# A change to a kernel

A Trainium2 kernel in raw Bass. Each change is traced through the code before it is run; then its result is given, and at the end why.

## The inputs

From the reference program:

~~~python
D_MODEL = 1024
BATCH = 1
SEQ = 512
DEPTH = 1
N_META = 16
CHUNK = 128
PAD = CHUNK - N_META
RET_HEADS = 4
RET_DK = D_MODEL // RET_HEADS
RET_DV = 2 * RET_DK
SB_HEADS = D_MODEL // 64
SB_DH = 64
D_FF = -(-8 * D_MODEL // (3 * 256)) * 256
ROPE_BASE = 10000.0
NORM_EPS = 1e-6
GN_EPS = 1e-5
PROJ_SPLIT = (
    RET_HEADS * RET_DK,
    RET_HEADS * RET_DK,
    RET_HEADS * RET_DV,
    RET_HEADS * RET_DV,
    SB_HEADS * SB_DH,
    SB_HEADS * SB_DH,
    SB_HEADS * SB_DH,
    D_MODEL,
    D_MODEL,
)
PROJ_WIDTH = sum(PROJ_SPLIT)
HEAD_DIM = 64
MIX_WIDTH = D_MODEL
W_A = MIX_WIDTH // 2
W_B = MIX_WIDTH - W_A
N_HEADS_A = W_A // HEAD_DIM
N_HEADS_B = W_B // HEAD_DIM
CONV_A_WIDTH = 3
CONV_B_WIDTH = 31
IN_PROJ_WIDTH = 3 * W_A + 2 * W_B
D_FF_2 = ((8 * D_MODEL // 3 + 255) // 256) * 256
RMS_EPS = 1e-6
LN_EPS = 1e-5
_drawn_inputs = setup_inputs
def setup_inputs(seed=0):
    out = dict(first_inputs(seed))
    for name, value in second_inputs(seed + 1).items():
        if name != "x":
            out[name + "_2"] = value
    return out
def setup_inputs(seed=0):
    import zlib
    import numpy as np
    out = dict(_drawn_inputs(seed))
    spreads = {}
    factors = {'norm_mix_post': 2.669,
     'norm_ffn_pre': 2.716,
     'norm_ffn_post': 12.965,
     'conv_b_bias_2': 43.416,
     'ln_b_gain_2': 155.24,
     'ln_b_bias_2': 200.0,
     'pre_mix_norm_2': 4.566,
     'post_mix_norm_2': 15.38,
     'pre_ffn_norm_2': 3.675,
     'post_ffn_norm_2': 17.784,
     'meta_tokens_2': 2.678}
    for name, (base, spread) in spreads.items():
        noise = np.random.default_rng([zlib.crc32(name.encode()), seed]).standard_normal(out[name].shape)
        drawn = base * np.exp(spread * noise) if base else spread * noise
        out[name] = __import__('jax').numpy.asarray(drawn.astype(out[name].dtype))
    for name, factor in factors.items():
        out[name] = (out[name] * factor).astype(out[name].dtype)
    return out
~~~

## The kernel

This version passes the check below. Parts that the changes do not touch are left out, as marked.

~~~python
from contextlib import ExitStack
import numpy as np
import concourse.bass as bass
from concourse import mybir
F32 = mybir.dt.float32
F32R = mybir.dt.float32r
ACT = mybir.ActivationFunctionType
ALU = mybir.AluOpType
P = 128
D = 1024
DT = D // P
SEQ = 512
# ... lines 13 to 17 left out
UNIT = 2048
RET_HEADS, RET_DK, RET_DV = 4, 256, 512
# ... lines 20 to 99 left out
class Early:
# ... lines 101 to 103 left out
        self.order = len(earlier)
# ... lines 105 to 108 left out
    def add(self, k):
# ... lines 110 to 146 left out
class Steps:
    def __init__(self, sem, names):
        self.sem, self.names, self.n = sem, list(names), 0
        self.index = {x: k for k, x in enumerate(self.names)}
        assert len(self.index) == len(self.names)
    def at(self, name, i=0):
        return self.index[name] + 1 + len(self.names) * i
    def step(self, name):
        want = self.names[self.n % len(self.names)]
        assert name == want, (name, want)
        self.n += 1
        return self.sem, 1
def build(nc, units, xfm, meta2, consts, dec, vecs, out):
    ctx = ExitStack()
    def sb(name, shape, dt=F32, where=ctx, align=32):
        return where.enter_context(nc.sbuf_tensor(name, shape, dt, align_bytes=align))
# ... lines 163 to 168 left out
    acc = sb("acc", [P, DT, SEQ])
    w_raw = [sb(f"w_raw{n}", [P, UNIT]) for n in range(2)]
    w_hi = [sb(f"w_hi{n}", [P, UNIT], F32R) for n in range(2)]
    w_lo = [sb(f"w_lo{n}", [P, UNIT], F32R) for n in range(2)]
# ... lines 173 to 240 left out
    wx_raw = sb("wx_raw", [P, 3, UNIT // 4], where=raws)
# ... lines 242 to 246 left out
    ffns = ExitStack()
    M_hi = sb("M_hi", [P, 2, 2, SEQ], F32R, ffns, 512)
    M_lo = sb("M_lo", [P, 2, 2, SEQ], F32R, ffns, 512)
    silu_a = sb("silu_a", [P, 2, SEQ], F32, ffns)
    gate_in = sb("gate_in", [P, 2, SEQ], F32, ffns)
    h_sq = gate_in[:, 0, :]
    eps_v = sb("eps_v", [P, SEQ], F32, ffns)
    std_conv = silu_a[:, :, :].rearrange("p a b -> p (a b)")[:, 0:FULL]
    early = ExitStack()
    first_hi = [M_hi[:, :, :, :].rearrange("p a b c -> p (a b c)"), sb("first_hi", [P, UNIT], F32R, early)[:, :]]
    first_lo = [M_lo[:, :, :, :].rearrange("p a b c -> p (a b c)"), sb("first_lo", [P, UNIT], F32R, early)[:, :]]
    early.close()
    T_hi = sb("T_hi", [P, 3, DT // 2, HT], F32R, ffns, 256)
    T_lo = sb("T_lo", [P, 3, DT // 2, HT], F32R, ffns, 256)
    t_parts = ExitStack()
    t_raw = sb("t_raw", [P, 4, DT // 2, HT], F32, t_parts)
    t_parts.close()
    wx_hi = [sb(f"wx_hi{n}", [P, 3, UNIT // 4], F32R, ffns) for n in range(2)]
    wx_lo = [sb(f"wx_lo{n}", [P, 3, UNIT // 4], F32R, ffns) for n in range(2)]
    up_in = sb("up_in", [P, 2, SEQ], F32, ffns)
    T3_raw = up_in[:, :, :].rearrange("p a (b c) -> p (a b) c", b=2)
    ffns.close()
    conv_sig = sb("conv_sig", [P, 2, FULL])
    glu = sb("glu", [P, CT, TAPS_B - 1 - META + FULL])
    glu_val = sb("glu_val", [P, 2, FULL])
    c_in = sb("c_in", [P, 2, FULL])
    u_in = sb("u_in", [P, 2, FULL])
    b_in = sb("b_in", [P, 2, SEQ])
    c_sum = u_in[:, :, 0:SEQ]
    z = sb("z", [P, CT, SEQ])
    y2_hi = sb("y2_hi", [P, DT, SEQ], F32R, align=512)
    y2_lo = sb("y2_lo", [P, DT, SEQ], F32R, align=512)
    consts_in = sem("consts_in")
# ... lines 280 to 358 left out
    t_sums = Steps(sem("t_sums"), ["b12", "b11", "t1", "b22", "t3", "t2", "b21", "t4"])
    t_low = Steps(sem("t_low"), ["t1_lo", "t2_lo", "t4_lo", "t3_lo"])
    t_high = Steps(sem("t_high"), ["t1_hi", "t2_hi", "t4_hi", "t3_hi"])
    wx_first = Steps(sem("wx_first"), ["s3", "s1"])
    wx_second = Steps(sem("wx_second"), ["s2", "s4"])
    wx_hi_ready = sem("wx_hi_ready")
    wx_lo_ready = sem("wx_lo_ready")
    eps_ready = sem("eps_ready")
    eps_added = sem("eps_added")
    acc_zero = sem("acc_zero")
# ... lines 369 to 388 left out
    def index7(n, k, c):
        return 2 * (PAIRS7 * n + k - FIRST7) + c
# ... lines 391 to 411 left out
    def as_f32(ap):
        return ap.bitcast(F32)
# ... lines 414 to 427 left out
    def _(sync):
# ... lines 429 to 436 left out
        constant(acc[:, 0:2, :].rearrange("p a b -> p (a b)")[:, 0:N_CMAT * P], 1)
# ... lines 438 to 481 left out
        for n in range(2):
            sync.wait_ge(post_half, DT * Early(7).order + 4 * n + 4)
# ... lines 484 to 489 left out
    def _(pool):
        nc.gpsimd.memset(ones[:, :], 1.0).then_inc(ones_ready, 1)
        pool.wait_ge(x_lo_ready, DT)
        for r in range(2):
            other = slice(SB_DH * (1 - r), SB_DH * (2 - r))
            for n, x in enumerate((K_hi, K_lo)):
                if r or n:
                    pool.wait_ge(keys_padded, 2 * r + n)
                nc.gpsimd.memset(as_f32(x[other, :, r, :]), 0.0).then_inc(keys_padded, 1)
        for n, x in enumerate((VM_hi[MROWS:P, :, :], VM_lo[MROWS:P, :, :], m_hi[MROWS:P, :], m_lo[MROWS:P, :])):
            pool.wait_ge(keys_padded, 4 + n)
            nc.gpsimd.memset(as_f32(x), 0.0).then_inc(keys_padded, 1)
        pool.wait_ge(keys_padded, 8)
        pool.wait_ge(cmat_ready, 1)
        nc.gpsimd.memset(acc[:, :, :], 0.0).then_inc(memset_done, 1)
        pool.wait_ge(strip_free, START["head0"][1])
        nc.gpsimd.memset(ret[:, :, :], 0.0).then_inc(ret_zero, 1)
        for x in (RVM_hi, RVM_lo, SM_hi, SM_lo):
            nc.gpsimd.memset(as_f32(x[:, :]), 0.0).then_inc(ret_zero, 1)
        for n in range(2):
            if n:
                for u in range(*ADDED):
                    pool.wait_ge(w_neg_ready, u - ADDED[0] + 1)
                    pool.dma_start(as_f32(w_lo[u % 2][:, :]), w_raw[u % 2][:, :], accum_op=ALU.add)\
                        .then_inc(w_lo_added[u % 2], 16)
            pool.wait_ge(post_done, (2 * n + 1) * DT)
            gain = VEC["pre_ffn" + ("2" if n else "")]
            half = DT // 2
            def quarter(name, dst, below, late):
                rows = slice(half * below, half * (below + 1))
                of_rows = vec[:, gain + half * below:gain + half * (below + 1)].unsqueeze(2).broadcast_to([P, half, HT])
                nc.gpsimd.tensor_tensor(dst, h[:, rows, META + HT * late:META + HT * (late + 1)], of_rows, ALU.mult)\
                    .then_inc(*t_sums.step(name))
                pool.wait_ge(t_sums.sem, t_sums.at(name, n))
# ... lines 524 to 539 stand in the diff
                pool.wait_ge(w_loaded[slot], 16 * (at.loads(j) + 1))
                if not (type(idx) is int and idx == 0):
                    pool.wait_ge(wx_lo_ready, idx)
                nc.gpsimd.tensor_tensor(wx_raw[:, 1, :], q[:, 0, :], q[:, 2, :], ALU.add).then_inc(*wx_first.step("s3"))
                pool.wait_ge(wx_first.sem, wx_first.at("s3", idx))
# ... lines 545 to 552 stand in the diff
                k = 3 + 2 * i
                for j, (kk, c) in ((0, (1, 0)), (3, (1, 1)), (4, (2, 0)), (5, (2, 1))):
                    first_sums(at, j, index7(n, k + kk, c))
            loop(pool, 3, period)
            at = Place("ffn9" + tag)
            first_sums(at, 0, index7(n, FF_PAIRS - 1, 0))
            first_sums(at, 1, index7(n, FF_PAIRS - 1, 1))
    @block.tensor
    def _(pe):
        def mm3(dst, w2, x2, first, last, sig=None):
            nc.tensor.matmul(dst, w2[0], x2[0], start=first, stop=False, skip_group_check=True)
            nc.tensor.matmul(dst, w2[0], x2[1], start=False, stop=False, skip_group_check=True)
# ... lines 565 to 574 left out
        def take(at, s, after_wide=None):
# ... lines 576 to 579 left out
        def unit(at, j, s, kind, width, x, cs=None, ready=None, after_wide=False, together=2):
            weights_ready(at, j)
            w = [ring3(r[at.ring(j)], kind) for r in (w_hi, w_lo)]
            tiles = {"P": 8, "R": 4, "E": 4, "D": 2}[kind]
# ... lines 584 to 586 left out
            for group in groups:
                for c in group:
                    take(at, s + c, c if after_wide else None)
                for k in range(tiles):
                    if ready and group is groups[0]:
                        pe.wait_ge(*ready(k))
                    for c in group:
                        for n, (a, b) in enumerate(halves):
# ... lines 595 to 601 left out
        def seq_of(hi, lo):
            return lambda k, a, b: (hi[:, k, a - META:b - META], lo[:, k, a - META:b - META])
        def sums(n, width, ks=range(DT)):
# ... lines 605 to 607 left out
            for k in ks:
                pe.wait_ge(sq_done, DT * n + k + 1)
                for hf, (a, b) in enumerate(halves):
# ... lines 611 to 626 left out
            tiles = {"P": 8, "R": 4, "E": 4, "D": 2}[kind]
# ... lines 628 to 631 left out
        def half_sums(n, part):
            e, cols = Early(n), TOKENS[part]
            dst = psum[:, e.sums(part), 0:cols.stop - cols.start]
            if part == 0:
                pe.wait_ge(std_ready, 2 * n - 1)
                pe.wait_ge(sq_added, DT * n + e.first - 1)
                pe.wait_ge(sq_half_added, e.add(DT - 3))
# ... lines 639 to 651 left out
        def first_sums():
            for k, src in ((DT - 3, normed[:, 0, :]), (DT - 1, sq[:, (DT - 1) % 2, :])):
                pe.wait_ge(*((sq_done, DT) if k == DT - 1 else (sq_added, DT - 2)))
                for hf, (a, b) in enumerate(((0, HALF), (HALF, FULL))):
                    m = nc.tensor.matmul(psum[:, 6 + hf, 0:HALF], ones[:, :], src[:, a:b], start=k < DT - 1,
                                         stop=k == DT - 1, skip_group_check=True)
                m.then_inc(sq_added, 1)
# ... lines 659 to 663 left out
        first_sums()
        keep_warm(16)
        def split(hi, lo, *ix):
            return hi[ix], lo[ix]
        ALL = slice(None)
        def value_strip(at, j, s, half, meta):
# ... lines 670 to 672 left out
            parts = [(0, n * 256, split(X_hi, X_lo, ALL, ALL, slice(META + b * P, META + (b + 1) * P)))
                     for n, b in enumerate((2 * half, 2 * half + 1))]
# ... lines 675 to 688 left out
        def key_strip(at, j, s, ready=None, first=False):
# ... lines 690 to 692 left out
            for k in range(DT):
# ... lines 694 to 696 left out
                for n, (a, b) in enumerate(((0, HALF), (HALF, FULL))):
# ... lines 698 to 819 left out
        at = Place("quad_start")
# ... lines 821 to 832 left out
        at = Place("quad_end").four()
# ... lines 834 to 909 left out
        at = Place("head0")
# ... lines 911 to 1045 left out
        pe.wait_ge(std_half, 2 * Early(3).order + 1)
# ... lines 1047 to 1049 left out
        at = Place("conv_b")
# ... lines 1051 to 1070 left out
        at = Place("conv_a")
# ... lines 1072 to 1074 left out
        at = Place("w_out2_a").eight()
# ... lines 1076 to 1090 left out
        at = Place("w_out2_b").eight()
# ... lines 1092 to 1104 left out
    def _(act):
        def a(out_, in_, f, **kw):
            return nc.scalar.activation(out_, in_, f, **kw)
        def split_hi(at, j):
            act.wait_ge(w_loaded[at.ring(j)], 16 * (at.loads(j) + 1))
            u = at.unit(j)
            if type(u) is int and added(u + 2):
                a(w_lo[at.ring(j)][:, :], w_raw[at.ring(j)][:, :], ACT.Copy, scale=-1.0).then_inc(w_neg_ready, 1)
            a(place_of(at.unit(j) + 2, at.ring(j))[0], w_raw[at.ring(j)][:, :], ACT.Copy).then_inc(w_hi_ready, 1)
        def strips(at, s, n=1):
            act.wait_ge(strip_done, at.strip(s) + n)
        def norm(n, src, width, k_split=None, first=None):
# ... lines 1117 to 1137 left out
            a(dst, ps, ACT.Ln, scale=1.0 / D, bias=g_col(eps, 0)).then_inc(std_ready, 1)
            act.wait_ge(std_ready, 2 * n + 1)
            a(dst, dst, ACT.Exp, scale=-0.5).then_inc(std_ready, 1)
            if n % 4 == 2:
                a(eps_v[:, :], ps, ACT.Identity, scale=NORM_EPS / P, bias=g_col("eps_v", 0)).then_inc(eps_ready, 1)
            if k_split is not None:
                for k in range(DT):
                    act.wait_ge(norm_scaled, scaled(n) + k + 1)
                    a(X_hi[:, k, 0:width] if width == FULL else X_hi[:, k, META:FULL],
                      normed[:, k % 2, 0:width], ACT.Copy).then_inc(x_hi_ready, 1)
# ... lines 1148 to 1162 left out
        a(cmat[:, :, :].rearrange("p a b -> p (a b)"), acc[:, 0:2, :].rearrange("p a b -> p (a b)")[:, 0:N_CMAT * P],
          ACT.Copy).then_inc(cmat_ready, 1)
        H1, H0 = slice(SEQ, PACKED), slice(0, SEQ)
        def softplus(g):
# ... lines 1167 to 1170 left out
            for n, cols, ready in ((1, H1, "abs2"), (0, H0, "abs0")):
                act.wait_ge(hd_act.sem, hd_act.at(ready, g))
                a(sp[:, cols], sp[:, cols], ACT.Exp, scale=-1.0).then_inc(*hd_act.step(f"exp{n}"))
# ... lines 1174 to 1176 left out
            for n, cols, ready in ((1, H1, "sp2"), (0, H0, "sp0")):
                act.wait_ge(hd_dve.sem, hd_dve.at(ready, g))
                a(sp_hi[:, cols], sp[:, cols], ACT.Copy).then_inc(*hd_act.step(f"hi{n}"))
        def weights(g):
            act.wait_ge(hd_dve.sem, hd_dve.at("all3", g))
            a(sp_all_hi[:, :], sp[:, 0:SEQ], ACT.Copy).then_inc(*hd_act.step("all_hi"))
            for half, cols, parts in ((1, H1, (1, 2)), (0, H0, (0,))):
# ... lines 1184 to 1188 left out
                a(a_hi[:, cols], a_f[:, cols], ACT.Copy).then_inc(*hd_act.step(f"a_hi{half}"))
        def meta_softplus(p):
# ... lines 1191 to 1193 left out
            a(m_f[0:MROWS, :], m_f[0:MROWS, :], ACT.Exp, scale=-1.0).then_inc(*mk_act.step("m_exp"))
# ... lines 1195 to 1197 left out
            a(m_hi[0:MROWS, :], m_f[0:MROWS, :], ACT.Copy).then_inc(*mk_act.step("m_hi"))
        def meta_weights(p):
# ... lines 1200 to 1202 left out
            a(m_hi[0:MROWS, :], m_f[0:MROWS, :], ACT.Copy).then_inc(*mk_act.step("am_hi"))
# ... lines 1204 to 1209 left out
        def query_hi(t, at, s):
            strips(at, s)
            a(Q_hi[:, t, :], psum[:, at.bank(s), :], ACT.Copy, scale=SB_DH ** -0.5).then_inc(*qk_act.step("Q_hi"))
        def value_hi(at, half):
# ... lines 1214 to 1217 left out
            if half == 0:
                act.wait_ge(strip_free, at.strip(0) + 1)
                a(VM_hi[0:MROWS, :, :], VM[0:MROWS, :, :], ACT.Copy).then_inc(*v_act.step("VM_hi"))
        def y_hi(t, p):
            act.wait_ge(y_out, p + 1)
            a(Y_hi[:, t, :], Y[:, :], ACT.Copy).then_inc(y_hi_ready, 1)
# ... lines 1224 to 1255 left out
        at = Place("quad_start")
        act.wait_ge(x_lo_ready, DT)
        a(XM[:, :, 0:2 * META].rearrange("p k (r m) -> p k r m", r=2),
          as_f32(X_lo[:, :, 0:META]).unsqueeze(2).broadcast_to([P, DT, 2, META]), ACT.Copy).then_inc(quad_ready, 1)
        a(XM[:, :, 2 * META:3 * META], as_f32(X_hi[:, :, 0:META]), ACT.Copy).then_inc(quad_ready, 1)
# ... lines 1261 to 1263 left out
        for x in (V_hi, V_lo):
            a(x[:, :, 1, :], ones[:, 0:SB_DH].unsqueeze(1).broadcast_to([P, 2 * BLOCKS, SB_DH]), ACT.Copy,
              scale=0.0).then_inc(quad_ready, 1)
# ... lines 1267 to 1273 left out
        at = Place("quad_end")
# ... lines 1275 to 1290 left out
        def turned_hi(x, hi, width, i):
            for t in range(2):
                act.wait_ge(t_dve.sem, t_dve.at(f"{x}_r{t + 1}", i))
                a(hi[:, t, :], turned[:, t, 0:width], ACT.Copy).then_inc(*t_act.step(f"R{x.upper()}_hi{t}"))
# ... lines 1295 to 1297 left out
        def head_body(at, i, has_next):
            act.wait_ge(r_dve.sem, r_dve.at("S3", i))
            a(S_hi[:, :], S_f[:, :], ACT.Copy).then_inc(*r_act.step("S_hi"))
            act.wait_ge(r_dve.sem, r_dve.at("SM", i))
            a(SM_hi[0:2 * META, :], SM_f, ACT.Copy).then_inc(*r_act.step("SM_hi"))
            act.wait_ge(r_pe.sem, r_pe.at("v_half", i))
            split_hi(at, 0)
            for b in range(BLOCKS):
                strips(at, b)
                a(VZ_hi[:, b, :], psum[:, b, :], ACT.Copy).then_inc(*r_act.step(f"V_hi{b}"))
            act.wait_ge(r_pe.sem, r_pe.at("v_meta", i))
            a(RVM_hi[0:2 * META, :], psum[0:2 * META, 7, :], ACT.Copy).then_inc(*r_act.step("VM_hi"))
# ... lines 1310 to 1338 left out
            a(r_std[:, :], psum[:, 5, :], ACT.Ln, scale=1.0 / RET_DV, bias=g_col("gn_eps", 0))\
                .then_inc(*r_act.step("ln"))
            act.wait_ge(r_act.sem, r_act.at("ln", i))
            a(r_std[:, :], r_std[:, :], ACT.Exp, scale=-0.5).then_inc(*r_act.step("std"))
            for e in range(4):
                act.wait_ge(r_dve.sem, r_dve.at(f"z{e}", i))
                a(VZ_hi[:, e, :], RY[:, e, :], ACT.Copy).then_inc(*r_act.step(f"z_hi{e}"))
# ... lines 1346 to 1357 left out
        at = Place("head0")
# ... lines 1359 to 1366 left out
        at = Place("head_out")
        for k in range(DT):
            act.wait_ge(mixed, k + 1)
            a(X_hi[:, k, META:FULL], acc[:, k, :], ACT.Copy).then_inc(m_split_hi, 1)
            if k % 4 == 3:
                split_hi(at, k // 4)
        def full_square(n, k, at):
# ... lines 1374 to 1376 left out
            a(sq[:, k % 2, 0:SEQ] if k else sq_sum, acc[:, k, :], ACT.Square).then_inc(sq_done, 1)
        def half_square(n, k, part, at):
# ... lines 1379 to 1383 left out
            if part == 0 and k - 2 >= e.first:
                act.wait_ge(sq_half_added, e.add(k - 2))
            elif k > 2:
                act.wait_ge(sq_added, DT * n + k - 2)
            a(sq[:, k % 2, cols], acc[:, k, cols], ACT.Square).then_inc(sq_done if part else sq_half, 1)
        def half_std(n, part):
# ... lines 1390 to 1392 left out
            else:
                act.wait_ge(sum_half, e.order + 1)
                act.wait_ge(norm_scaled, scaled(n))
            ready, before = (std_ready, 2 * n) if part else (std_half, 2 * e.order)
            eps = "no_eps" if n % 4 == 3 else "norm_eps"
            a(std[:, cols], psum[:, e.sums(part), 0:cols.stop - cols.start], ACT.Ln, scale=1.0 / D, bias=g_col(eps, 0))\
                .then_inc(ready, 1)
            act.wait_ge(ready, before + 1)
            a(std[:, cols], std[:, cols], ACT.Exp, scale=-0.5).then_inc(ready, 1)
        def x_hi_of(n, k, part, gain):
            c0, c1 = COLUMNS[part]
            act.wait_ge(*((post_done, DT * (n // 2) + k + 1) if part else (post_half, DT * Early(n).order + k + 1)))
            a(X_hi[:, k, c0:c1], h[:, k, c0:c1], ACT.Copy, scale=g_col(gain, k))\
                .then_inc(x_hi_ready if part else x_hi_half, 1)
        at = Place("w_out")
# ... lines 1408 to 1430 left out
        def ffn(tag, n):
            def sigmoids(at, s, i):
                for c in range(2):
                    act.wait_ge(strip_free, at.strip(s + c) + 1)
                    a(silu_a[:, c, :], gate_in[:, c, :], ACT.Sigmoid).then_inc(*f_act.step(f"sig{c}"))
            def hidden(i, dst):
                act.wait_ge(f_dve.sem, f_dve.at("prod", i))
                a(dst, silu_a[:, :, :], ACT.Copy).then_inc(*f_act.step("M_hi"))
            def slot(n):
                return M_hi[:, n % 2, :, :]
            def sums_hi(at, j, idx):
# ... lines 1442 to 1454 stand in the diff
                split_hi(at, 1)
                gate(at, 4, 2, lambda: hidden(base + 1, slot(1)))
                strips(at, 6)
                split_hi(at, 2)
                downs(at, 2, -2)
            def takes(at, s, idx, dst, between=None):
                r1 = psum[:, at.bank(s), 0:HT]
                act.wait_ge(c7_pe.sem, c7_pe.at("P6", idx))
                a(dst[:, 0, 0:HT], r1, ACT.Copy).then_inc(*c7_act.step("a"))
                if between:
                    between()
                strips(at, s)
                act.wait_ge(c7_dve.sem, c7_dve.at("u2", idx))
                a(dst[:, 0, 0:HT], r1, ACT.Copy).then_inc(strip_free, 1)
            def gate(at, s, k, between):
                act.wait_ge(f_dve.sem, f_dve.at("act1", base + k - 1))
                takes(at, s, index7(n, k, 0), gate_in, between)
# ... lines 1472 to 1475 left out
            def downs(at, k, s):
                gated(k)
                strips(at, s + 12)
                sums_hi(at, 3, index7(n, k, 1))
                split_hi(at, 3)
                strips(at, s + 16)
                sums_hi(at, 4, index7(n, k + 1, 0))
                split_hi(at, 4)
                takes(at, s + 17, index7(n, k, 1), up_in)
            def pair_and_gate(at, k, up_next, down_next):
                strips(at, -1)
                sums_hi(at, -1, index7(n, k, 1))
# ... lines 1488 to 1490 left out
                sums_hi(at, 0, index7(n, k + 1, 0))
                split_hi(at, 0)
                takes(at, 3, index7(n, k, 1), up_in, lambda: gated(k))
# ... lines 1494 to 1496 left out
                else:
                    sums_hi(at, 1, index7(n, k + 1, 1))
# ... lines 1499 to 1505 left out
            def final(at, k):
                pair_and_gate(at, k, 0, False)
                takes(at, 9, index7(n, k + 1, 1), up_in, lambda: gated(k + 1))
                strips(at, 11)
                split_hi(at, 3)
                hidden(base + k + 1, last_hidden(wx_hi, at.ring(0)))
# ... lines 1512 to 1537 left out
        at = Place("ffn_end")
        act.wait_ge(w_loaded[at.ring(0)], 16 * (at.loads(0) + 1))
        a(w_lo[at.ring(0)][:, :], w_raw[at.ring(0)][:, :], ACT.Copy, scale=-1.0).then_inc(w_neg_ready, 1)
        def pre_square(k, part):
            a_, b_ = (HALF, FULL) if part else (0, HALF)
            act.wait_ge(*((post_done, DT + k + 1) if part else (post_half, DT * Early(3).order + k + 1)))
# ... lines 1544 to 1548 left out
        def pre_std(part):
# ... lines 1550 to 1552 left out
            a(std_conv[:, cols], psum[:, 6 + part, 0:HALF], ACT.Ln, scale=1.0 / D, bias=g_col("norm_eps", 0))\
                .then_inc(ready, 1)
            act.wait_ge(ready, earlier + 1)
            a(std_conv[:, cols], std_conv[:, cols], ACT.Exp, scale=-0.5).then_inc(ready, 1)
        def conv_hi(k, part):
            cols = slice(HALF, FULL) if part else slice(0, HALF)
            act.wait_ge(*((norm_scaled, scaled(4) + k + 1) if part else (scaled_pre, k + 1)))
            a(X_hi[:, k, cols], normed[:, k % 2, cols], ACT.Copy).then_inc(x_hi_ready if part else x_hi_pre, 1)
# ... lines 1561 to 1570 left out
        a(place_of(at.unit(0) + 2, at.ring(0))[0], w_raw[at.ring(0)][:, :], ACT.Copy).then_inc(w_hi_ready, 1)
# ... lines 1572 to 1580 left out
        at = Place("conv_b")
        def take(at, s, n, f, dst, free=None):
# ... lines 1583 to 1590 left out
        for t in range(CT):
            if t >= 2:
                act.wait_ge(c_dve.sem, c_dve.at(f"glu{t - 2}"))
            for n, (f, dst) in enumerate(((ACT.Sigmoid, conv_sig), (ACT.Copy, glu_val))):
# ... lines 1595 to 1597 left out
        at = Place("conv_a")
        for half in range(2):
            for j, (dst, n, free) in enumerate(((c_in, FULL, (y2_ready, 2)), (u_in, FULL, (y2_ready, 2)), (b_in, SEQ, (y2_ready, 2)))):
                take(at, 6 * half + 2 * j, n, ACT.Copy, dst, free if half else None)
                if j < 2:
                    split_hi(at, 3 * half + j)
            for t in (2 * half, 2 * half + 1):
                act.wait_ge(c_dve.sem, c_dve.at(f"ya{t}"))
                a(y2_hi[:, t, :], c_in[:, t % 2, 0:SEQ], ACT.Copy).then_inc(*c_act.step(f"y_hi{t}"))
            split_hi(at, 3 * half + 2)
        at = Place("w_out2_a").eight()
        def first_half(ms):
            for m in ms:
                strips(at, m)
                a(acc[:, m, :], strip_view(at.bank(m), SEQ), ACT.Copy).then_inc(strip_free, 1)
# ... lines 1613 to 1620 left out
        a(std[:, 0:SEQ], psum[:, VAR_BANK, :], ACT.Ln, scale=1.0 / WB, bias=g_col("ln_eps", 0)).then_inc(*c_act.step("ln"))
        act.wait_ge(c_act.sem, c_act.at("ln"))
        a(std[:, 0:SEQ], std[:, 0:SEQ], ACT.Exp, scale=-0.5).then_inc(*c_act.step("std"))
        use("sigmoid")
        def z_hi(t):
            act.wait_ge(c_dve.sem, c_dve.at(f"yb{t}"))
            a(y2_hi[:, CT + t, :], z[:, t, :], ACT.Copy).then_inc(*c_act.step(f"zhi{t}"))
# ... lines 1628 to 1638 left out
        at = Place("w_out2_b")
# ... lines 1640 to 1667 left out
    def _(dve):
        v = nc.vector
        def split_lo(at, j):
            dve.wait_ge(w_hi_ready, at.unit(j) + 3)
            hi, lo = place_of(at.unit(j) + 2, at.ring(j))
            v.tensor_tensor(lo, w_raw[at.ring(j)][:, :], as_f32(hi), ALU.subtract).then_inc(w_lo_ready, 1)
        def strips(at, s, n=1):
# ... lines 1675 to 1684 left out
        def stt(out_, in0, scalar, in1, op0, op1):
            return v.scalar_tensor_tensor(out=out_, in0=in0, scalar=scalar, in1=in1, op0=op0, op1=op1)
        def norm_split(n, s, width, gain):
            dve.wait_ge(std_ready, 2 * n + 2)
            cols = slice(0, FULL) if width == FULL else slice(META, FULL)
            def lo(k):
                dve.wait_ge(x_hi_ready, DT * s + k + 1)
                v.tensor_tensor(X_lo[:, k, cols], normed[:, k % 2, 0:width], as_f32(X_hi[:, k, cols]),
                                ALU.subtract).then_inc(x_lo_ready, 1)
            for k in range(DT):
                if k >= 2:
                    dve.wait_ge(x_lo_ready, DT * s + k - 1)
                stt(normed[:, k % 2, 0:width], h[:, k, cols], g_col(gain, k), std[:, 0:width],
                    ALU.mult, ALU.mult).then_inc(norm_scaled, 1)
# ... lines 1699 to 1701 left out
        def norm_add(n, p, gain, then=None):
            dve.wait_ge(std_ready, 2 * n + 2)
            for k in range(DT):
                stt(normed[:, k % 2, 0:SEQ], acc[:, k, :], g_col(gain, k), std[:, 0:SEQ],
                    ALU.mult, ALU.mult).then_inc(norm_scaled, 1)
# ... lines 1707 to 1718 left out
        def add_squares(n, k):
# ... lines 1720 to 1723 left out
            v.tensor_tensor(dst, dst, sq[:, k % 2, 0:SEQ if n else FULL], ALU.add).then_inc(sq_added, 1)
        def add_half_squares(n, k, part):
# ... lines 1726 to 1730 left out
            if part == 0 and k > e.first:
                dve.wait_ge(sq_half_added, e.add(k - 1))
# ... lines 1733 to 1736 left out
        def half_strip(n, at, k, part, copy=False):
# ... lines 1738 to 1749 left out
        def add_halves(n, gain, part, then, ks=range(DT)):
            e, cols, (c0, c1) = Early(n), TOKENS[part], COLUMNS[part]
            done, before = (norm_scaled, scaled(n)) if part else (scaled_half, DT * e.order)
            dve.wait_ge(*((std_ready, 2 * n + 2) if part else (std_half, 2 * e.order + 2)))
# ... lines 1754 to 1765 left out
        def split_half(n, gain, k, part):
# ... lines 1767 to 1769 left out
            stt(X_lo[:, k, c0:c1], h[:, k, c0:c1], g_col(gain, k), as_f32(X_hi[:, k, c0:c1]),
                ALU.mult, ALU.subtract).then_inc(x_lo_ready if part else x_lo_half, 1)
# ... lines 1772 to 1804 left out
        def softplus(g, first=None, between=None, then=None):
# ... lines 1806 to 1815 left out
            for n, cols in ((1, slice(SEQ, PACKED)), (0, slice(0, SEQ))):
                dve.wait_ge(hd_act.sem, hd_act.at(f"hi{n}", g))
# ... lines 1818 to 1821 left out
            for b in range(1, BLOCKS):
                dve.wait_ge(hd_dve.sem, hd_dve.at(f"all{b - 1}" if b > 1 else "sp_lo0", g))
                v.tensor_tensor(sp[:, b * P:SEQ], sp[:, b * P:SEQ], sp[:, KEY_OFF[b]:KEY_OFF[b] + KEY_LEN[b]],
                                ALU.add).then_inc(*hd_dve.step(f"all{b}"))
# ... lines 1826 to 1833 left out
        def meta_softplus(p):
            dve.wait_ge(mk_act.sem, mk_act.at("m_ln", p))
            stt(m_f[0:MROWS, :], psum[0:MROWS, 7, :], 0.0, m_f[0:MROWS, :], ALU.max, ALU.add).then_inc(*mk_dve.step("m_sp"))
            dve.wait_ge(mk_act.sem, mk_act.at("m_hi", p))
            v.tensor_tensor(m_lo[0:MROWS, :], m_f[0:MROWS, :], as_f32(m_hi[0:MROWS, :]), ALU.subtract).then_inc(*mk_dve.step("m_lo"))
        def meta_weights(p):
            dve.wait_ge(mk_act.sem, mk_act.at("am_hi", p))
            v.tensor_tensor(m_lo[0:MROWS, :], m_f[0:MROWS, :], as_f32(m_hi[0:MROWS, :]), ALU.subtract).then_inc(*mk_dve.step("am_lo"))
# ... lines 1842 to 1846 left out
        def y_lo(t, p):
            dve.wait_ge(y_hi_ready, p + 1)
            v.tensor_tensor(Y_lo[:, t, :], Y[:, :], as_f32(Y_hi[:, t, :]), ALU.subtract).then_inc(y_lo_ready, 1)
# ... lines 1850 to 1860 left out
        def meta_keys_of(t, at, s):
# ... lines 1862 to 1865 left out
            v.tensor_copy(KM_lo[:, :].rearrange("p (h r m) -> p h r m", h=2, r=2),
                          as_f32(K_lo[:, t, :, 0:META]).unsqueeze(1).broadcast_to(twice)).then_inc(km_ready, 1)
# ... lines 1868 to 1890 left out
        def add_up(dst, at, s, ms, norm=None):
            for n, m in enumerate(ms):
# ... lines 1893 to 1895 left out
                if norm and m == 1 and norm % 4 == 3:
                    dve.wait_ge(sq_done, DT * norm + 1)
                    dve.wait_ge(eps_ready, norm // 4 + 1)
                    v.tensor_tensor(sq_sum, sq_sum, eps_v[:, :], ALU.add).then_inc(eps_added, 1)
# ... lines 1900 to 1958 left out
        at = Place("quad_start")
# ... lines 1960 to 1971 left out
        at = Place("quad_end").four()
# ... lines 1973 to 1994 left out
        def second_tile(x, s, width, at, i, hi, lo):
# ... lines 1996 to 2001 left out
            v.tensor_tensor(fold(spare[1]), strip_view(at.bank(s), width), cos, ALU.mult).then_inc(strip_free, 1)
# ... lines 2003 to 2019 left out
        def head_body(at, i, has_next):
            dve.wait_ge(r_pe.sem, r_pe.at("scores", i))
            dve.wait_ge(decay_loaded, 16 * (i + 1))
            for b in range(BLOCKS):
                v.tensor_tensor(S_f[:, KEY_OFF[b]:KEY_OFF[b] + KEY_LEN[b]],
                                psum[:, 4 + KEY_BANK[b], KEY_COL[b]:KEY_COL[b] + KEY_LEN[b]],
                                decay[:, 0, 0:KEY_LEN[b]], ALU.mult).then_inc(*r_dve.step(f"S{b}"))
# ... lines 2027 to 2029 left out
            v.tensor_tensor(S_lo[:, :], S_f[:, :], as_f32(S_hi[:, :]), ALU.subtract).then_inc(*r_dve.step("S_lo"))
# ... lines 2031 to 2034 left out
            for b in range(BLOCKS):
                dve.wait_ge(r_act.sem, r_act.at(f"V_hi{b}", i))
                v.tensor_tensor(VZ_lo[:, b, :], psum[:, b, :], as_f32(VZ_hi[:, b, :]), ALU.subtract).then_inc(strip_free, 1)
# ... lines 2038 to 2041 left out
            for e in range(4):
                dve.wait_ge(r_act.sem, r_act.at(f"g_sig{e}", i))
                v.tensor_tensor(silu_g[:, e, :], silu_g[:, e, :], strip_view(at.bank(4 + e), SEQ), ALU.mult)\
# ... lines 2045 to 2050 left out
            for e in range(1, 4):
                dve.wait_ge(r_dve.sem, r_dve.at(f"y{e}" if e == 1 else f"ys{e - 1}", i))
                v.tensor_tensor(S_f[:, 0:SEQ], RY[:, 0, :] if e == 1 else S_f[:, 0:SEQ], RY[:, e, :],
                                ALU.add).then_inc(*r_dve.step(f"ys{e}"))
            dve.wait_ge(r_pe.sem, r_pe.at("mean", i))
            for e in range(4):
                stt(RY[:, e, :], psum[:, 4, :], -1.0 / RET_DV, RY[:, e, :], ALU.mult, ALU.add)\
# ... lines 2058 to 2061 left out
            for e in range(1, 4):
# ... lines 2063 to 2065 left out
                v.tensor_tensor(squares[0], squares[0], squares[e], ALU.add).then_inc(*r_dve.step(f"sqs{e}"))
            v.tensor_tensor(RY[:, :, :], RY[:, :, :], silu_g[:, :, :], ALU.mult).then_inc(*r_dve.step("yg"))
# ... lines 2068 to 2077 left out
            def z_lo(e):
                dve.wait_ge(r_act.sem, r_act.at(f"z_hi{e}", i))
                v.tensor_tensor(VZ_lo[:, e, :], RY[:, e, :], as_f32(VZ_hi[:, e, :]), ALU.subtract)\
                    .then_inc(*r_dve.step(f"z_lo{e}"))
            for e in range(4):
                v.tensor_tensor(RY[:, e, :], RY[:, e, :], r_std[:, :], ALU.mult).then_inc(*r_dve.step(f"z{e}"))
# ... lines 2084 to 2094 left out
            else:
                for n in range(3):
                    ms = range(3 * n, min(3 * n + 3, DT))
                    for m in ms:
                        dve.wait_ge(strip_free, at.strip(8 + m) + 1)
                        v.tensor_tensor(ret[:, m, :], ret[:, m, :], gate[:, m, 0:SEQ], ALU.mult)\
                            .then_inc(gate_used, 1)
                    for m in ms:
                        dve.wait_ge(gate_used, DT + m + 1)
                        v.tensor_tensor(acc[:, m, :], acc[:, m, :], ret[:, m, :], ALU.add).then_inc(premixed, 1)
                    split_lo(at, 5 + n)
        at = Place("head0")
# ... lines 2107 to 2115 left out
        gates("gate_b", lambda m, gate: v.tensor_tensor(acc[:, m, :], acc[:, m, :], gate, ALU.mult)
# ... lines 2117 to 2121 left out
        at = Place("head_out").four()
        def mixed_lo(m):
            dve.wait_ge(m_split_hi, m + 1)
            v.tensor_tensor(X_lo[:, m, META:FULL], acc[:, m, :], as_f32(X_hi[:, m, META:FULL]), ALU.subtract)\
                .then_inc(m_split_lo, 1)
        for m in range(DT):
            strips(at, m)
            dve.wait_ge(premixed, m + 1)
            v.tensor_tensor(ret[:, m, :], strip_view(at.bank(m), SEQ), gate[:, m, 0:SEQ], ALU.mult)\
# ... lines 2131 to 2134 left out
            v.tensor_tensor(acc[:, m, :], acc[:, m, :], ret[:, m, :], ALU.add).then_inc(mixed, 1)
# ... lines 2136 to 2138 left out
        def out_product(phase, n):
            at = Place(phase).four()
            for m in range(6):
                strips(at, m)
                v.tensor_copy(acc[:, m, :], strip_view(at.bank(m), SEQ)).then_inc(strip_free, 1)
# ... lines 2144 to 2155 left out
        def ffn(tag, n):
            def gates_in(at, s):
                for c in range(2):
                    strips(at, s + c)
                    v.tensor_tensor(gate_in[:, c, :], strip_view(at.bank(s + c), SEQ), std[:, 0:SEQ], ALU.mult)\
                        .then_inc(strip_free, 1)
            def gates(i):
                for c in range(2):
                    dve.wait_ge(f_act.sem, f_act.at(f"sig{c}", i))
                    v.tensor_tensor(silu_a[:, c, :], silu_a[:, c, :], gate_in[:, c, :], ALU.mult)\
                        .then_inc(*f_dve.step(f"act{c}"))
            def ups(at, s, i):
                for c in range(2):
                    strips(at, s + c)
                    dve.wait_ge(f_dve.sem, f_dve.at(f"act{c}", i))
                    v.tensor_tensor(silu_a[:, c, :], silu_a[:, c, :], strip_view(at.bank(s + c), SEQ), ALU.mult)\
# ... lines 2172 to 2174 left out
            def hidden_lo(i, hi, lo):
                dve.wait_ge(f_act.sem, f_act.at("M_hi", i))
                v.tensor_tensor(lo, silu_a[:, :, :], as_f32(hi), ALU.subtract).then_inc(*f_dve.step("M_lo"))
            def slot(n):
                return M_hi[:, n % 2, :, :], M_lo[:, n % 2, :, :]
            def sums_of(at, j, idx):
                q = quarters(w_raw[at.ring(j)])
                dve.wait_ge(wx_first.sem, wx_first.at("s1", idx))
                v.tensor_tensor(wx_raw[:, 0, :], q[:, 0, :], q[:, 2, :], ALU.add).then_inc(*wx_second.step("s2"))
                dve.wait_ge(wx_second.sem, wx_second.at("s2", idx))
                v.tensor_tensor(wx_raw[:, 2, :], q[:, 1, :], wx_raw[:, 0, :], ALU.add).then_inc(*wx_second.step("s4"))
            def sums_lo(at, j, idx):
                dve.wait_ge(wx_hi_ready, idx + 1)
                v.tensor_tensor(wx_lo[at.ring(j)][:, :, :], wx_raw[:, :, :], as_f32(wx_hi[at.ring(j)][:, :, :]), ALU.subtract)\
                    .then_inc(wx_lo_ready, 1)
            def add_down(at, s, ms):
                add_up(acc, at, s + ms[0], ms)
            def token_lo(t, name, scale):
                dve.wait_ge(t_high.sem, t_high.at(f"{name}_hi", n))
                stt(T_lo[:, t, :, :], t_raw[:, t + 1, :, :], scale, as_f32(T_hi[:, t, :, :]), ALU.mult, ALU.subtract)\
# ... lines 2195 to 2207 stand in the diff
                chain(at, 4, index7(n, 2, 0), gate_in)
                split_lo(at, 1)
                corner22(at, 4, index7(n, 2, 0), gate_in)
                hidden_lo(base + 1, *slot(1))
                gate_corners(at, 4, 2)
                dve.wait_ge(acc_zero, n + 1)
                downs(at, 2, -2)
            def chain(at, s, idx, dst):
                dve.wait_ge(c7_act.sem, c7_act.at("a", idx))
                v.tensor_tensor(dst[:, 0, HT:SEQ], dst[:, 0, 0:HT], psum[:, at.bank(s), HT:SEQ], ALU.add)\
                    .then_inc(*c7_dve.step("u2"))
                dve.wait_ge(c7_pe.sem, c7_pe.at("P7", idx))
                dve.wait_ge(c7_dve.sem, c7_dve.at("u2", idx))
                v.tensor_tensor(dst[:, 1, HT:SEQ], dst[:, 0, HT:SEQ], psum[:, at.bank(s + 1), 0:HT], ALU.add)\
                    .then_inc(*c7_dve.step("u3"))
            def corner22(at, s, idx, dst):
                dve.wait_ge(c7_pe.sem, c7_pe.at("P5", idx))
                dve.wait_ge(c7_dve.sem, c7_dve.at("u3", idx))
                stt(dst[:, 1, HT:SEQ], psum[:, at.bank(s + 2), 0:HT], -1.0, dst[:, 1, HT:SEQ], ALU.mult, ALU.subtract)\
                    .then_inc(*c7_dve.step("c22"))
            def corner21(at, s, dst):
                strips(at, s + 1)
                dve.wait_ge(strip_free, at.strip(s) + 1)
                stt(dst[:, 1, 0:HT], psum[:, at.bank(s + 1), 0:HT], -1.0, dst[:, 0, HT:SEQ], ALU.mult, ALU.subtract)\
                    .then_inc(strip_free, 1)
            def corner12(at, s, dst):
                strips(at, s + 2)
                dve.wait_ge(strip_free, at.strip(s + 1) + 1)
                v.tensor_tensor(dst[:, 0, HT:SEQ], dst[:, 0, HT:SEQ], psum[:, at.bank(s + 2), 0:HT], ALU.add)\
                    .then_inc(strip_free, 1)
            def deviate(at, s, k, c):
                dve.wait_ge(strip_free, at.strip(s + 2 - c) + 1)
                if c:
                    dve.wait_ge(c7_dve.sem, c7_dve.at("c22", index7(n, k, 0)))
                v.tensor_tensor(gate_in[:, c, :], gate_in[:, c, :], std[:, 0:SEQ], ALU.mult)\
                    .then_inc(*g_dve.step(f"g{c}"))
            def gated(k):
                for c in (1, 0):
                    dve.wait_ge(f_act.sem, f_act.at(f"sig{1 - c}", base + k))
                    v.tensor_tensor(silu_a[:, c, :], silu_a[:, c, :], gate_in[:, c, :], ALU.mult)\
# ... lines 2248 to 2253 left out
            def prod(at, s, k):
# ... lines 2255 to 2257 left out
                dve.wait_ge(c7_dve.sem, c7_dve.at("c22", index7(n, k, 1)))
                dve.wait_ge(f_dve.sem, f_dve.at("act1", base + k))
                v.tensor_tensor(silu_a[:, :, :], silu_a[:, :, :], up_in[:, :, :], ALU.mult)\
                    .then_inc(*f_dve.step("prod"))
            def pair_and_gate(at, k, up_next, down_next):
                g, u, g2 = index7(n, k, 0), index7(n, k, 1), index7(n, k + 1, 0)
# ... lines 2264 to 2275 left out
                if not down_next:
                    sums_of(at, 1, index7(n, k + 1, 1))
                prod(at, 3, k)
                if not down_next:
                    sums_lo(at, 1, index7(n, k + 1, 1))
# ... lines 2281 to 2285 left out
            def downs(at, k, s):
                u, g = index7(n, k, 1), index7(n, k + 1, 0)
# ... lines 2288 to 2301 left out
                sums_of(at, 5, index7(n, k + 1, 1))
# ... lines 2303 to 2306 left out
            def final(at, k):
                u2 = index7(n, k + 1, 1)
# ... lines 2309 to 2315 left out
                hidden_lo(base + k + 1, *(last_hidden(x, at.ring(0)) for x in (wx_hi, wx_lo)))
# ... lines 2317 to 2332 left out
            add_up(acc, at, 0, range(2), post)
# ... lines 2334 to 2345 left out
        def conv_split(part, ks):
            cols = slice(HALF, FULL) if part else slice(0, HALF)
            done = norm_scaled if part else scaled_pre
            hi, lo, earlier = (x_hi_ready, x_lo_ready, 2 * DT) if part else (x_hi_pre, x_lo_pre, 0)
            dve.wait_ge(*((std_ready, 10) if part else (std_pre, 2)))
            for k in range(ks.start, ks.stop + 1):
                if ks.start + 1 < k < ks.stop:
                    dve.wait_ge(lo, earlier + k - 1)
                if k < ks.stop:
                    stt(normed[:, k % 2, cols], h[:, k, cols], g_col("pre_mix2", k), std_conv[:, cols], ALU.mult, ALU.mult)\
                        .then_inc(done, 1)
                if k > ks.start:
                    dve.wait_ge(hi, earlier + k)
                    v.tensor_tensor(X_lo[:, k - 1, cols], normed[:, (k - 1) % 2, cols], as_f32(X_hi[:, k - 1, cols]),
                                    ALU.subtract).then_inc(lo, 1)
        add_halves(3, "post_ffn", 0, lambda k: None)
        add_halves(3, "post_ffn", 1, lambda k: None, range(4))
        dve.wait_ge(post_half, DT * (Early(3).order + 1))
# ... lines 2364 to 2452 left out
        for t in range(CT):
            stt(z[:, t, :], psum[:, MEAN_BANK, :], -1.0 / WB, z[:, t, :], ALU.mult, ALU.add).then_inc(*c_dve.step(f"zc{t}"))
# ... lines 2455 to 2458 left out
        for t in range(CT):
            v.tensor_tensor(z[:, t, :], z[:, t, :], std[:, 0:SEQ], ALU.mult).then_inc(*c_dve.step(f"zn{t}"))
# ... lines 2461 to 2472 left out
        at = Place("w_out2_b").eight()
# ... lines 2474 to 2506 left out
def constants():
# ... lines 2508 to 2526 left out
    scale = RET_DK ** -0.5
# ... lines 2528 to 2620 left out
~~~

## The check

Each version is built for the chip and then run in the instruction-level simulator with its race detector on. The run must end, and the outputs must be finite and agree with the reference within bounds. A version can fail by a data race, a semaphore race, a deadlock, NaN or inf, wrong values, a read of memory that it has not written, or a refusal by the build. The simulator fills memory that was never written with NaN and refuses most reads of bytes that still belong to an earlier tile.

## Change 1, to the kernel above

~~~diff
--- before.py
+++ after.py
@@ -524,16 +524,6 @@
             def joined(name, dst, a, b, op):
                 nc.gpsimd.tensor_tensor(dst, a, b, op).then_inc(*t_sums.step(name))
                 pool.wait_ge(t_sums.sem, t_sums.at(name, n))
-            b12, t1, t2, t4 = (t_raw[:, x, :, :] for x in range(4))
-            quarter("b12", b12, 0, 1)
-            quarter("b11", t1, 0, 0)
-            joined("t1", t1, t1, b12, ALU.subtract)
-            quarter("b22", t2, 1, 1)
-            joined("t3", T3_raw, t2, b12, ALU.subtract)
-            joined("t2", t2, t2, t1, ALU.add)
-            quarter("b21", t4, 1, 0)
-            joined("t4", t4, t4, t2, ALU.subtract)
-            nc.gpsimd.memset(acc[:, :, :], 0.0).then_inc(acc_zero, 1)
             def first_sums(at, j, idx):
                 slot = at.ring(j)
                 q = quarters(w_raw[slot])
@@ -545,8 +535,19 @@
                 nc.gpsimd.tensor_tensor(q[:, 2, :], q[:, 2, :], q[:, 3, :], ALU.add).then_inc(*wx_first.step("s1"))
             tag = "_2" if n else ""
             at = Place("ffn1" + tag)
+            b12, t1, t2, t4 = (t_raw[:, x, :, :] for x in range(4))
+            quarter("b12", b12, 0, 1)
+            quarter("b11", t1, 0, 0)
+            joined("t1", t1, t1, b12, ALU.subtract)
+            quarter("b22", t2, 1, 1)
+            joined("t3", T3_raw, t2, b12, ALU.subtract)
+            joined("t2", t2, t2, t1, ALU.add)
             pool.wait_ge(std_ready, 2 * (4 * n + 2) + 2)
-            for j, (k, c) in ((0, (2, 0)), (3, (2, 1)), (4, (3, 0)), (5, (3, 1))):
+            first_sums(at, 0, index7(n, 2, 0))
+            quarter("b21", t4, 1, 0)
+            joined("t4", t4, t4, t2, ALU.subtract)
+            nc.gpsimd.memset(acc[:, :, :], 0.0).then_inc(acc_zero, 1)
+            for j, (k, c) in ((3, (2, 1)), (4, (3, 0)), (5, (3, 1))):
                 first_sums(at, j, index7(n, k, c))
             def period(i):
                 at = Place("ffn" + tag, i, 6, 20, 2)
@@ -1442,13 +1443,16 @@
                 act.wait_ge(wx_second.sem, wx_second.at("s4", idx))
                 a(wx_hi[at.ring(j)][:, :, :], wx_raw[:, :, :], ACT.Copy).then_inc(wx_hi_ready, 1)
             def wholes(at):
-                for t, (name, scale) in enumerate((("t1", 1.0), ("t2", -1.0), ("t4", -1.0))):
+                def token_hi(t, name, scale):
                     act.wait_ge(t_sums.sem, t_sums.at(name, n))
                     a(T_hi[:, t, :, :], t_raw[:, t + 1, :, :], ACT.Copy, scale=scale).then_inc(*t_high.step(f"{name}_hi"))
+                token_hi(0, "t1", 1.0)
+                token_hi(1, "t2", -1.0)
                 sigmoids(at, 0, base + 1)
                 strips(at, 1)
                 sums_hi(at, 0, index7(n, 2, 0))
                 split_hi(at, 0)
+                token_hi(2, "t4", -1.0)
                 strips(at, 3)
                 act.wait_ge(t_sums.sem, t_sums.at("t3", n))
                 a(late_half(X_hi), T3_raw, ACT.Copy).then_inc(*t_high.step("t3_hi"))
@@ -2195,13 +2199,14 @@
                     .then_inc(*t_low.step(f"{name}_lo"))
             def wholes(at):
                 hidden_lo(base, *slot(0))
-                for t, (name, scale) in enumerate((("t1", 1.0), ("t2", -1.0), ("t4", -1.0))):
-                    token_lo(t, name, scale)
+                token_lo(0, "t1", 1.0)
+                token_lo(1, "t2", -1.0)
                 gates_in(at, 0)
                 sums_of(at, 0, index7(n, 2, 0))
                 gates(base + 1)
                 sums_lo(at, 0, index7(n, 2, 0))
                 split_lo(at, 0)
+                token_lo(2, "t4", -1.0)
                 dve.wait_ge(t_high.sem, t_high.at("t3_hi", n))
                 v.tensor_tensor(late_half(X_lo), T3_raw, as_f32(late_half(X_hi)), ALU.subtract).then_inc(*t_low.step("t3_lo"))
                 ups(at, 2, base + 1)
~~~

### Trace

1. The hunks in order.
 - Pool, first hunk: the eight `t_sums` steps and the `acc` memset (`acc_zero`) leave their place ahead of `first_sums`.
 - Pool, second hunk: b12, b11, t1, b22, t3, t2 now stand before the `std_ready` wait. Then come `first_sums(at, 0, ...)` (`w_raw`, `wx_raw`, `wx_first`), b21, t4 and the memset. The loop keeps j = 3, 4, 5.
 - ACT: the loop over `t_raw[:, 1..3]` into `T_hi` becomes `token_hi`. t1 and t2 stay in front; t4 moves behind `sums_hi(at, 0, ...)` and `split_hi(at, 0)`.
 - DVE: `token_lo(2, "t4", -1.0)` moves behind `sums_of`, `sums_lo` and `split_lo`.

2. Step counters. `t_sums` is built with the names b12, b11, t1, b22, t3, t2, b21, t4, and the new Pool order calls `step` in exactly that order, since `first_sums` steps only `wx_first`. For n=0, t4 is count 8; for n=1 it is 16. `t_high` and `t_low` are t1, t2, t4, t3, and the new order on ACT and DVE still has t4 before t3. `wx_first` still alternates s3, s1, with j=0 first. Every `assert name == want` holds.

3. Can the new order deadlock? Pool reaches `first_sums(at, 0)` after t2 and `std_ready` 2*(4n+2)+2, which is 6 for n=0 and 14 for n=1. Then it needs `w_loaded[slot]` and, for a nonzero index, `wx_lo_ready` of earlier units. It waits on no t4 result. ACT's `sums_hi` waits for s4, s4 for s2, and s2 for s1, which Pool gives before b21. ACT's `token_hi(2)` waits for t4, which Pool gives after s1 with only its own `t_sums` waits between. DVE's `token_lo(2)` waits for `t4_hi`. The printed waits form no cycle.

4. The `acc` memset now follows the `std_ready` wait. Its consumer waits with `dve.wait_ge(acc_zero, n + 1)` before `downs`, still after it. The memset being later frees nothing early. That closes.

5. Operands: the moved instructions are unchanged `tensor_tensor`, `memset`, `activation` and `scalar_tensor_tensor` forms over SBUF. No new buffer is added, so legality and space are unchanged.

6. Where does `t_raw` live? It is opened in `t_parts` after `T_lo`, and `t_parts.close()` follows at once. Then `wx_hi0`, `wx_hi1`, `wx_lo0`, `wx_lo1` and `up_in` are opened in `ffns`. With released space reused from the same start, some of them share bytes with `t_raw`. Sizes per partition with HT = 256 (SEQ 512 in two halves) and DT // 2 = 4: each quarter of `t_raw` is 4*256*4 = 4096 bytes. Offsets from the start:
 - b12 0 to 4096, t1 4096 to 8192, t2 8192 to 12288, t4 12288 to 16384.
 - Each `wx` tensor is 3*512*4 = 6144 bytes: `wx_hi0` 0 to 6144, `wx_hi1` 6144 to 12288, `wx_lo0` 12288 to 18432, `wx_lo1` 18432 to 24576.
 - `up_in`, and with it `T3_raw`, starts at 24576, outside `t_raw`.
 This also explains why t3 goes to `T3_raw` and may be read late, while t1, t2 and t4 were all consumed before the first `wx` write.

7. Did the old order protect these bytes? ACT ran `token_hi` for t4 before `sums_hi`, and Pool had finished t4 before that through `act.wait_ge(t_sums.sem, ...)`. DVE ran `token_lo` for t4 before `sums_of` and `sums_lo`. So every `t_raw` access preceded the `wx_hi` and `wx_lo` writes. The change moves t4 past them.

8. Which slot is `at.ring(0)` for `ffn1`? The body of `Place` is left out, but the lists have two entries, so both are traced.
 Ring 0: `sums_hi` writes `wx_hi0`, bytes 0 to 6144, over b12 and half of t1. Pool's last use of those is the t2 join, before s1; ACT's and DVE's token work on t1 precedes s4. That part is ordered. Then `sums_lo` writes `wx_lo0`, 12288 to 18432, waiting only for `wx_hi_ready`, idx + 1. Meanwhile Pool, after s1, runs `quarter("b21", t4, 1, 0)` and `joined("t4", ...)` on 12288 to 16384. Does anything order the two? `wx_hi_ready` follows s4, s2 and s1, and b21 comes after s1 on Pool. DVE has no `t4` wait until `token_lo(2)`, later than `sums_lo`. Unordered write against write. ACT's `token_hi(2)` also reads t4 while DVE may write `wx_lo0`; it follows `sums_hi` and `split_hi` without waiting for `wx_lo_ready`.

9. Ring 1: `sums_hi` writes `wx_hi1`, 6144 to 12288, which contains all of t2. Pool's `joined("t4", t4, t4, t2, ALU.subtract)` reads t2 after b21. The ACT write waits for s4 only, and that chain reaches back to s1, issued before b21 and t4. Could ACT's earlier `strips(at, 1)` or `sigmoids` order it through PE? For PE to depend on `t4` through `t_high`/`t_low` t4, which ACT and DVE issue only after `sums_hi` and `sums_lo`, would be a cycle. `acc_zero` is printed only as a DVE wait before `downs`. So Pool's read of t2 races with ACT's write. In this case `wx_lo1` misses t4.

10. Program order does not rescue this: the Trainium skill's architecture page states that engines have independent instruction streams and synchronize only through semaphores, so unsynced access to the same memory is a hazard.

11. Remaining places. `w_raw` for j=0 is altered in place by `first_sums` (`q[:, 2]`), and `sums_of` reads it after s1 as before. `late_half(X_hi)` still waits for t3 and for `strips(at, 3)`. b21 reads `h` and `vec`; no printed line writes `h` in this stretch.

12. Weighing. Counters, waits and operands hold. The shared bytes do not: on ring 0 `wx_lo0` and t4 collide, on ring 1 `wx_hi1` and t2 collide, and neither pair has a semaphore between them. Wrong values could follow, but the unordered pair is met first by the race detector. The assumption carried is that the closed stack's bytes are reused from the same start, which the layout of the names strongly indicates. The forecast is a data race in the first feed-forward block.

Verdict before the run: it fails with a data race (chance of passing: 5 in 100).

### Result

The version failed with a data race.

~~~text
RaceCondition: Single-core race (core 0)
WRITE(wx_lo0) without proper synchronization with prior op READ(t_raw) which is Activation instruction #592, but this WRITE is only synchronized with Activation instructions through #590.
Prior Instruction I-10589 : ACT Activation wait:S[t_sums]>=8 out=[dt.float32r@T_hi_set+2048:[[3072, 128], [1, 1024]]] in=[dt.float32@t_raw_set+3072:[[4096, 128], [1, 1024]], 0, -1, 0] func=ActivationFunctionType.Copy  update:S[t_high]++1
Current Instruction I-13017 : DVE TensorTensor wait:S[wx_hi_ready]>=1 out=[dt.float32r@wx_lo0_set:[[1536, 128], [1, 1536]]] in=[dt.float32@wx_raw_set:[[1536, 128], [1, 1536]], dt.float32@wx_hi0_set:[[1536, 128], [1, 1536]]] op=AluOpType.subtract  update:S[wx_lo_ready]++1
~~~

## Trying a fix

Step 8 found it: DVE's `sums_lo` writes `wx_lo0`, unordered against the ACT read of t4 (`t_sums` >= 8) in `t_raw`. Keeping the early unit requires t4, and t2 until Pool's join, outside that unit's `wx` slots, on ring 1 too (step 9).

~~~diff
--- before.py
+++ after.py
@@ -260,6 +260,8 @@
     T_lo = sb("T_lo", [P, 3, DT // 2, HT], F32R, ffns, 256)
     t_parts = ExitStack()
-    t_raw = sb("t_raw", [P, 4, DT // 2, HT], F32, t_parts)
+    t_raw = sb("t_raw", [P, 6, DT // 2, HT], F32, t_parts)
     t_parts.close()
+    def t_places(r):
+        return [t_raw[:, x, :, :] for x in (4, 1, 2 - 2 * r, 5 - 2 * r)]
     wx_hi = [sb(f"wx_hi{n}", [P, 3, UNIT // 4], F32R, ffns) for n in range(2)]
     wx_lo = [sb(f"wx_lo{n}", [P, 3, UNIT // 4], F32R, ffns) for n in range(2)]
@@ -536,5 +538,5 @@
             tag = "_2" if n else ""
             at = Place("ffn1" + tag)
-            b12, t1, t2, t4 = (t_raw[:, x, :, :] for x in range(4))
+            b12, t1, t2, t4 = t_places(at.ring(0))
             quarter("b12", b12, 0, 1)
             quarter("b11", t1, 0, 0)
@@ -1446,5 +1448,5 @@
                 def token_hi(t, name, scale):
                     act.wait_ge(t_sums.sem, t_sums.at(name, n))
-                    a(T_hi[:, t, :, :], t_raw[:, t + 1, :, :], ACT.Copy, scale=scale).then_inc(*t_high.step(f"{name}_hi"))
+                    a(T_hi[:, t, :, :], t_places(at.ring(0))[t + 1], ACT.Copy, scale=scale).then_inc(*t_high.step(f"{name}_hi"))
                 token_hi(0, "t1", 1.0)
                 token_hi(1, "t2", -1.0)
@@ -2194,12 +2196,12 @@
             def add_down(at, s, ms):
                 add_up(acc, at, s + ms[0], ms)
-            def token_lo(t, name, scale):
+            def token_lo(r, t, name, scale):
                 dve.wait_ge(t_high.sem, t_high.at(f"{name}_hi", n))
-                stt(T_lo[:, t, :, :], t_raw[:, t + 1, :, :], scale, as_f32(T_hi[:, t, :, :]), ALU.mult, ALU.subtract)\
+                stt(T_lo[:, t, :, :], t_places(r)[t + 1], scale, as_f32(T_hi[:, t, :, :]), ALU.mult, ALU.subtract)\
                     .then_inc(*t_low.step(f"{name}_lo"))
             def wholes(at):
                 hidden_lo(base, *slot(0))
-                token_lo(0, "t1", 1.0)
-                token_lo(1, "t2", -1.0)
+                token_lo(at.ring(0), 0, "t1", 1.0)
+                token_lo(at.ring(0), 1, "t2", -1.0)
                 gates_in(at, 0)
                 sums_of(at, 0, index7(n, 2, 0))
@@ -2207,5 +2209,5 @@
                 sums_lo(at, 0, index7(n, 2, 0))
                 split_lo(at, 0)
-                token_lo(2, "t4", -1.0)
+                token_lo(at.ring(0), 2, "t4", -1.0)
                 dve.wait_ge(t_high.sem, t_high.at("t3_hi", n))
                 v.tensor_tensor(late_half(X_lo), T3_raw, as_f32(late_half(X_hi)), ALU.subtract).then_inc(*t_low.step("t3_lo"))
~~~

It should pass. On ring 0, t2 starts at 8192 in `wx_hi1` and t4 at 20480 in `wx_lo1`; on ring 1 they start at 0 and 12288. Those slots await a later unit, behind both t4 token steps. Pool finishes b12 and t1 before s1; their ACT and DVE reads precede s4. Six quarters total 24576 bytes, exactly the four `wx` tensors. The remaining risk is a left-out use of `t_raw` or of the newly covered bytes. Chance of passing: 86 in 100.

The patched version passed the check.

The run confirms that the layout is race-free in the simulator; the patched version was not run on a chip. The patch cures the fault: it moves the bytes, adds no wait and keeps the early unit whole. `t_raw` now spans all four `wx` tensors. No run tests the ring 1 choice alone. "requires" is too strong: on ring 0, ACT's step on t4 could instead precede `sums_hi` and DVE's step `sums_of`, and on ring 1 ACT's step on t4 could precede `sums_hi`, giving up part of the late order.

## Why change 1 failed

The deciding rule, from the Trainium skill's architecture page, is that engines synchronize only through semaphores. Before the change, every token step on t4 stood ahead of `sums_hi` and `sums_lo`.

DVE's own `token_lo(2, ...)` now stands after `sums_lo`, so it reads overwritten bytes if t4 was finished first.

A chip would be harmed: by the code, either the low part of t4 comes from overwritten bytes, or Pool's t4 lands late and overwrites `wx_lo0`.

The trace in hindsight. The forecast was right. Step 8 decided it, and its reading of ring 0 holds.

The result settles the guess in steps 6 and 12 that closed bytes are reused, and shows ring 0 for the reported write, which step 8 left open because `Place` is left out. Step 9's collision of `wx_hi1` with t2 on ring 1 was not reported; whether the second block meets it rests on left-out lines. The patched version avoids it by choosing the quarters by `at.ring(0)`.

Step 8 notes that DVE's `token_lo(2)` comes later than `sums_lo`, but does not draw the consequence: on the same queue it reads overwritten bytes whenever Pool's t4 was finished before `sums_lo`. A wait for ACT's read alone would therefore not be a cure.

To carry over. When a change moves a late read or write of a temporary past another step, list in bytes which later-opened tensors reuse its closed allocation, and check, on every engine, that the accesses to the temporary, its own write included, either all end before a write to the shared bytes or all start after the last use of what that write put there.
